# A change to a kernel

A Trainium2 kernel in raw Bass. Each change is traced through the code before it is run; then its result is given, and at the end why.

## The inputs

From the reference program:

~~~python
D_MODEL = 1024
BATCH = 1
SEQ = 256
DEPTH = 2
N_MIXERS = 2
N_HEADS = 8
HEAD_DIM = D_MODEL // N_HEADS
ATTN_WIDTH = N_HEADS * HEAD_DIM
BLOCK = 256
TOPK_BLOCKS = 3
QUERY_CHUNK = 32
CONV_WIDTH = 3
D_FF = int(math.ceil((8 * D_MODEL / 3) / 256) * 256)
N_ATTN_LAYERS = (DEPTH + 1) // 2
N_CONV_LAYERS = DEPTH // 2
EPS = 1e-6
N_A_LAYERS = DEPTH // 2
N_B_LAYERS = DEPTH - N_A_LAYERS
MIX_W = D_MODEL
MEM_LEN = 256
MEM_HEADS = 4
MEM_HEAD_DIM = 64
MEM_W = MEM_HEADS * MEM_HEAD_DIM
SEQ_MIX_W = MIX_W - MEM_W
HGRN_EXPAND = 128
HGRN_HEADS = SEQ_MIX_W // HGRN_EXPAND
HGRN_DK = HGRN_EXPAND
HGRN_DV = SEQ_MIX_W // HGRN_HEADS
HGRN_CHUNK = 64
SB_HEAD_DIM = 64
SB_HEADS = SEQ_MIX_W // SB_HEAD_DIM
SB_BLOCK = 128
A_IN_W = 4 * SEQ_MIX_W + MEM_W
B_IN_W = SEQ_MIX_W + MEM_W
N_GROUPS = 4
EXPERTS_PER_GROUP = 4
N_EXPERTS = N_GROUPS * EXPERTS_PER_GROUP
TOP_K_IN_GROUP = 2
D_EXPERT = 256
DEEPNORM_ALPHA = (2 * DEPTH) ** 0.25
DEEPNORM_BETA = (8 * DEPTH) ** -0.25
def setup_inputs(seed=0):
    out = dict(first_inputs(seed))
    for name, value in second_inputs(seed + 1).items():
        if name != "x":
            out[name + "_2"] = value
    return out
def setup_inputs(seed=0):
    import zlib
    import numpy as np
    out = dict(_drawn_inputs(seed))
    spreads = {}
    factors = {'norm_mix': 3.464,
     'norm_ffn': 4.515,
     'q_gain': 8.0,
     'k_gain': 8.0,
     'mem_2': 3.461,
     'a_gnorm_2': 8.0,
     'w_mem_kv_2': 2.999,
     'b_group_2': 8.0,
     'b_router_2': 8.0}
    for name, (base, spread) in spreads.items():
        noise = np.random.default_rng([zlib.crc32(name.encode()), seed]).standard_normal(out[name].shape)
        drawn = base * np.exp(spread * noise) if base else spread * noise
        out[name] = __import__('jax').numpy.asarray(drawn.astype(out[name].dtype))
    for name, factor in factors.items():
        out[name] = (out[name] * factor).astype(out[name].dtype)
    return out
~~~

## The kernel

This version passes the check below. Parts that the changes do not touch are left out, as marked.

~~~python
import math
from contextlib import ExitStack, contextmanager
import concourse.bass as bass
from concourse import mybir
F32 = mybir.dt.float32
F32R = mybir.dt.float32r
U8 = mybir.dt.uint8
I32 = mybir.dt.int32
ALU = mybir.AluOpType
ACT = mybir.ActivationFunctionType
AX = mybir.AxisListType
P = 128
S = 256
TT = S // P
D = 1024
KT = D // P
NC = 512
UK = 4
RAW = 6
SPL = 3
DEPTH = 2
# ... lines 22 to 25 left out
NEXP = 16
GRP = 4
OVER = GRP - 1
NTILE = NEXP + OVER
# ... lines 30 to 32 left out
EPS = 1e-6
LN_EPS = 1e-5
ALPHA = (2 * DEPTH) ** 0.25
SLOT0 = 1024.0
class Count:
    def __init__(self, sem):
        self.sem, self.n, self.per, self.it = sem, 0, 0, None
    def value(self, ahead=0):
        return self.n + ahead if self.it is None else self.it * self.per + (self.n + ahead)
    def up(self, by=1):
        self.n += by
        return self.value()
# ... lines 45 to 73 left out
def build(nc, A, out):
    ctx = ExitStack()
    with ctx:
        def sb(name, shape, dt=F32):
            return ctx.enter_context(nc.sbuf_tensor(name, shape, dt))
        def sem(name):
            return ctx.enter_context(nc.semaphore(name))
        raw = [sb(f"raw{i}", [P, UK, NC]) for i in range(RAW)]
        wh = [sb(f"w_high{i}", [P, UK, NC], F32R) for i in range(SPL)]
        wl = [sb(f"w_low{i}", [P, UK, NC], F32R) for i in range(SPL)]
        xs = sb("x_rows", [P, TT, D])
# ... lines 85 to 88 left out
        mem_h, mem_l = (nc.alloc_sbuf_tensor_at(name, [P, KT, S], F32R, offset=features_at + i * KT * S * 4)
# ... lines 90 to 93 left out
        W = sb("scratch", [P, 41 * 256])
# ... lines 95 to 109 left out
        st = sb("stats", [P, 65])
# ... lines 111 to 130 left out
        lnv = W[:, 0:8 * 256].rearrange("p (g n) -> p g n", g=2)
# ... lines 132 to 150 left out
        ps = ctx.enter_context(nc.psum_tensor("ps", [P, 8, 512], F32))
# ... lines 152 to 158 left out
        row_loaded = sem("row_loaded")
# ... lines 160 to 165 left out
        h_split = sem("h_split")
        l_split = sem("l_split")
        unit_used = sem("unit_used")
        act_step = sem("act_step")
        dve_step = sem("dve_step")
# ... lines 171 to 177 left out
        root_ready = sem("root_ready")
        stat_ready = sem("stat_ready")
        x0_ready = sem("x0_ready")
        row0_ready = sem("row0_ready")
# ... lines 182 to 191 left out
        x_ready = sem("x_ready")
# ... lines 193 to 243 left out
        sel_turns = sem("sel_turns")
        turns_taken = sem("turns_taken")
        turn_high = sem("turn_high")
        y_high = sem("y_high")
        y_low = sem("y_low")
        y_half = sem("y_half")
        scaled0 = sem("scaled0")
        scattered = sem("scattered")
        scores_cleared = sem("scores_cleared")
# ... lines 253 to 258 stand in the diff
        used_until = PLAN["end"]
        first_rows = [cring[:, 0, :, :].rearrange("p k n -> p (k n)"), cring[:, 1, :, :].rearrange("p k n -> p (k n)"),
                      W[:, 16 * 256:24 * 256], W[:, 24 * 256:32 * 256], Z[:, :], FT[:, 8:16, :].rearrange("p k t -> p (k t)"),
                      FT[:, 0:8, :].rearrange("p k t -> p (k t)"), cring[:, 1, :, :].rearrange("p k n -> p (k n)")]
        silu_wide = W[:, 32 * 256:33 * 256].rearrange("p (k m) -> p k m", k=KT)
        mod_rows = FT[:, 0:2, :].rearrange("p a t -> p (a t)")
        levels_in = FT[:, 16:20, :].rearrange("p a t -> p (a t)")
        def layer0_acc(c):
            return accw[:, c - 4 if c < 6 else c - 2, :]
        def mod(which):
# ... lines 269 to 277 left out
        def moba_wave(w):
# ... lines 279 to 284 left out
            return dict(heads=heads, w=3 * P, spans=((0, P), (P, 3 * P)), turns=((0, 0), (P, P), (2 * P, 2 * P)),
                        blk=2 * w, nb=2, rows=P, turned=[two_rows(x) for x in (W[:, 20 * 256:24 * 256], W[:, 16 * 256:20 * 256], spare, W[:, 20 * 256:24 * 256])],
                        prob=[two_rows(spare), tv[:, :, NC:2 * NC], two_rows(Z[:, 0:1024]), two_rows(Z[:, 1024:2048])][w])
        def mem_wave(l, w):
            heads = []
            for a in range(2):
                r = slice(64 * a, 64 * a + 64)
# ... lines 292 to 296 left out
            places = [W[:, o * 256:o * 256 + 1024].rearrange("p (a c) -> p a c", a=2) for o in (16, 20)] if l else \
                [FT[:, 12:16, :].rearrange("p (a k) t -> p a (k t)", a=2), tv[:, :, 0:NC]]
# ... lines 299 to 351 left out
        def _(sp):
            xr = A["x"].rearrange("b (t p) d -> p (b t) d", p=P)
            wa = A["w_ada"][0].rearrange("(k p) n -> p k n", p=P)
            def first_ada(k):
                sp.dma_start(first_rows[k], wa[:, k, 0:4 * NC]).then_inc(ada_first[k], 16)
# ... lines 357 to 359 left out
            sp.dma_start(xs[:, :, :], xr).then_inc(x_loaded, 16)
# ... lines 361 to 364 left out
            hsp, lsp = Count(h_split), Count(l_split)
            n = [0]
            def load(src_a, src_b, dst_a, dst_b, j=0):
                u = n[0] + j
                slot = u % RAW
                if u >= RAW or hsp.it is not None:
                    sp.wait_ge(h_split, hsp.up())
                    sp.wait_ge(l_split, lsp.up())
                sp.dma_start(dst_a(raw[slot]), src_a).then_inc(raw_loaded[slot], 16)
                sp.dma_start(dst_b(raw[slot]), src_b).then_inc(raw_loaded[slot], 16)
# ... lines 375 to 490 left out
            xrd = Count(x_ready)
# ... lines 492 to 497 left out
        def _(pool):
            used = Count(ada_used)
# ... lines 500 to 519 left out
            xrd = Count(x_ready)
# ... lines 521 to 550 left out
            def apply_rows(turns):
                pool.wait_ge(x_ready, xrd.up())
                pool.wait_ge(xt_ready, 4 * turns - 4)
                first = {7: 1, 9: GRP + 1}
# ... lines 555 to 583 left out
        def _(act):
            step = Count(act_step)
            hsp, used = Count(h_split), Count(unit_used)
# ... lines 587 to 589 left out
            def split(j=0, waited=False):
                u = n[0] + j
                if u >= LIMIT:
                    return
                w = widths.get(u, NC)
                loaded = 32 * (u // RAW + 1)
                act.wait_ge(raw_loaded[u % RAW], loaded if hsp.it is None else hsp.it * 32 + loaded)
                if u >= SPL and not waited:
                    act.wait_ge(unit_used, used.up())
                act.activation(wh[u % SPL][:, :, 0:w], raw[u % RAW][:, :, 0:w], ACT.Copy).then_inc(h_split, 1)
                hsp.up()
# ... lines 601 to 605 left out
            rtr, xrd, x0r = Count(root_ready), Count(x_ready), Count(x0_ready)
            evac = Count(lin_evac)
            eps_col = {EPS: st[:, 60:61], LN_EPS: st[:, 61:62]}
            stat = Count(stat_ready)
# ... lines 610 to 612 left out
            def root_table():
                act.activation(st[:, 63:64], st[:, 60:61], ACT.Sqrt).then_inc(act_step, 1)
                act.wait_ge(act_step, step.up())
            sc0 = Count(scaled0)
            def ln_stats():
                root_table()
                act.wait_ge(stat_ready, stat.up())
                act.activation(st[:, 2:3], st[:, 57:58], ACT.Sqrt, bias=eps_col[LN_EPS]).then_inc(root_ready, 1)
                act.wait_ge(root_ready, rtr.up())
            def ln_rest(scale0=True):
                if scale0:
                    act.wait_ge(stat_ready, stat.up())
                    act.activation(xs[:, 0, :], xs[:, 0, :], ACT.Identity, bias=st[:, 6:7], scale=st[:, 4:5]).then_inc(scaled0, 1)
                    act.wait_ge(scaled0, sc0.up())
                act.wait_ge(stat_ready, stat.up())
                act.activation(st[:, 3:4], st[:, 59:60], ACT.Sqrt, bias=eps_col[LN_EPS]).then_inc(root_ready, 1)
                act.wait_ge(root_ready, rtr.up())
# ... lines 630 to 637 left out
            def rms_quarters():
                for a in range(2):
                    for t in range(TT):
                        c = slice(a * NC, (a + 1) * NC)
                        last = a == t == 1
# ... lines 643 to 736 left out
            def exps(waves, banks, w):
                act.wait_ge(nmax_ready, nmx.up())
                for a in range(2):
                    for t, (c0, c1) in enumerate(waves[w]["spans"]):
                        c = 4 * (w % 2) + 2 * a + t
                        i = act.activation(waves[w]["prob"][:, a, c0:c1], score_banks(w, banks)[:, a, c0:c1], ACT.Exp,
                                           bias=st[:, 8 + c:9 + c], accum_out=st[:, 16 + c:17 + c])
# ... lines 744 to 999 left out
            def root_logs(a):
                act.wait_ge(sq_sum, sqs.up())
                act.activation(two_heads(kd, a), ps[:, a, :].rearrange("p (b t) -> p b t", t=S), ACT.Ln, bias=eps_col[EPS],
                               scale=1.0 / P).then_inc(act_step, 1)
# ... lines 1004 to 1032 left out
            def moe(ph, scale, shift):
# ... lines 1034 to 1075 left out
                def over_in():
                    act.wait_ge(over_gathered, ovg.up())
                    for k in range(KT):
                        i = act.activation(in_windows[:, GRP, k, :], ps[:, 4 + k // 4, (k % 4) * P:(k % 4 + 1) * P], ACT.Identity,
                                           bias=shift[:, k:k + 1], scale=scale[:, k:k + 1])
# ... lines 1081 to 1089 left out
                def y_out(w):
                    act.wait_ge(unit_used, PLAN[ph] + 3 * (GRP * w + GRP - 1) + 5)
# ... lines 1092 to 1125 left out
                act.wait_ge(unit_used, PLAN[ph] + 3 * NTILE)
# ... lines 1127 to 1132 left out
            act.wait_ge(x_ready, xrd.up())
# ... lines 1134 to 1136 left out
            act.wait_ge(unit_used, PLAN["mem1"] + 2)
            mem_out_of(1)
            def kv_done(c):
                act.wait_ge(unit_used, PLAN["kv"] + 2 * c + 2)
            zr, lr, lar, ar = Count(s_ready), Count(l_ready), Count(la_ready), Count(a_ready)
            zr.n = len(MOBA) + len(MEM[0]) + len(MEM[1])
            def sb_abs(w):
                act.wait_ge(s_ready, zr.up())
                act.activation(sb_buf(w), sb_scores(w), ACT.Abs).then_inc(act_step, 1)
                act.wait_ge(act_step, step.up())
            def sb_exp(w):
                act.activation(sb_buf(w), sb_buf(w), ACT.Exp, scale=-1.0).then_inc(act_step, 1)
                act.wait_ge(act_step, step.up())
            def sb_log(w):
                act.activation(sb_buf(w), sb_buf(w), ACT.Ln, bias=1.0).then_inc(l_ready, 1)
# ... lines 1152 to 1157 left out
            features(18, 2, ACT.Copy, last=False, scale=64 ** -0.5)
# ... lines 1159 to 1171 left out
            features(0, 4, ACT.Copy, scale=64 ** -0.5)
# ... lines 1173 to 1178 left out
            features(4, 2, ACT.Copy, last=False, scale=64 ** -0.5)
# ... lines 1180 to 1196 left out
                    act.wait_ge(a_ready, ar.up())
                if i >= 3:
                    head_out(sb_out(i - 3), hh[:, i - 3, :])
                if i == 5:
                    act.activation(hh[:, HG:HG + 2, :], FT[:, 18:20, :], ACT.Copy).then_inc(hh_ready, 1)
                    hhr.up()
                if i == 6:
                    ahead(PLAN["wo2"])
            ahead(PLAN["wo2"] + 2)
            router_high()
# ... lines 1207 to 1214 stand in the diff
            hsp, lsp = Count(h_split), Count(l_split)
            n = [0]
            LIMIT = PLAN["end"]
            widths = narrow_units()
            def split(j=0):
                u = n[0] + j
                if u >= LIMIT:
                    return
                w = widths.get(u, NC)
                dve.wait_ge(h_split, hsp.up())
                dve.tensor_tensor(wl[u % SPL][:, :, 0:w], raw[u % RAW][:, :, 0:w],
                                             wh[u % SPL][:, :, 0:w].bitcast(F32), ALU.subtract).then_inc(l_split, 1)
                lsp.up()
            def ahead(upto):
                while n[0] < upto + SPL:
                    split()
                    n[0] += 1
            rtr, xrd, x0r = Count(root_ready), Count(x_ready), Count(x0_ready)
# ... lines 1233 to 1237 left out
            dve.memset(st[:, 61:62], LN_EPS).then_inc(dve_step, 1)
# ... lines 1239 to 1265 left out
            dve.tensor_scalar(scol[:, :], scol[:, :], 1.0, None, ALU.add).then_inc(dve_step, 1)
            dve.wait_ge(dve_step, step.up())
            dve.reciprocal(scol[:, :], scol[:, :]).then_inc(dve_step, 1)
# ... lines 1269 to 1290 left out
            def mod_cols(layer, which, bank):
# ... lines 1292 to 1296 left out
                dve.tensor_tensor(modB[:, o], m[:, 0:8], b[:, 0:8], ALU.add).then_inc(dve_step, 1)
                dve.wait_ge(dve_step, step.up())
                dve.tensor_tensor(modA[:, o], m[:, 8:16], b[:, 8:16], ALU.add).then_inc(dve_step, 1)
                dve.wait_ge(dve_step, step.up())
                dve.scalar_tensor_tensor(modA[:, o], modA[:, o], 1.0, gain, ALU.add, ALU.mult).then_inc(mod_taken, 1)
                dve.wait_ge(mod_taken, mtk.up())
            def mod_gate(g, bank):
                dve.wait_ge(mod_sums, msum.up())
                dve.tensor_tensor(gb[:, g, :], ps[:, bank:bank + 2, :].rearrange("p a b -> p (a b)"), gb[:, g, :], ALU.add).then_inc(mod_taken, 1)
                dve.wait_ge(mod_taken, mtk.up())
            def rms_apply():
                dve.wait_ge(root_ready, rtr.up())
                dve.reciprocal(st[:, 4:6], st[:, 2:4]).then_inc(dve_step, 1)
                dve.wait_ge(dve_step, step.up())
                dve.tensor_scalar(tv[:, 0, :], xs[:, 0, :], st[:, 4:5], None, ALU.mult).then_inc(dve_step, 1)
                dve.wait_ge(dve_step, step.up())
                dve.tensor_scalar(tv[:, 1, :], xs[:, 1, :], st[:, 5:6], None, ALU.mult).then_inc(xn_ready, 1)
                dve.wait_ge(xn_ready, xn.up())
            def rms_halves(between=None):
                for t in range(TT):
                    dve.wait_ge(root_ready, rtr.up())
                    dve.reciprocal(st[:, 4 + t:5 + t], st[:, 2 + t:3 + t]).then_inc(dve_step, 1)
                    dve.wait_ge(dve_step, step.up())
                    dve.tensor_scalar(tv[:, t, :], xs[:, t, :], st[:, 4 + t:5 + t], None, ALU.mult).then_inc(xn_ready, 1)
# ... lines 1321 to 1323 left out
                dve.wait_ge(xn_ready, xn.value())
            def bank_k(g):
                return ps[:, 4 + g, :].rearrange("p (k t) -> p k t", k=2)
            def low(g, bank=4):
                dve.wait_ge(hh_ready, hhr.up())
                dve.tensor_tensor(hl[:, 2 * g:2 * g + 2, :], bank_k(g + bank - 4),
                                            hh[:, 2 * g:2 * g + 2, :].bitcast(F32), ALU.subtract).then_inc(h_ready, 1)
                hr.up()
            def transposed_mod(scale, shift):
# ... lines 1333 to 1341 left out
                dve.wait_ge(v_ready, v.value())
# ... lines 1343 to 1367 left out
            r0r = Count(row0_ready)
# ... lines 1369 to 1442 left out
            def add_gated(g, after):
                for a in range(2):
                    for t in range(TT):
# ... lines 1446 to 1454 left out
                        last = a == t == 1
# ... lines 1456 to 1595 left out
            for m in (1, 2, 4, 8, 16, 32):
                pairs = block_decay(m).rearrange("p h (b c) -> p h b c", c=2)
                dve.tensor_tensor(block_decay(2 * m), pairs[:, :, :, 0], pairs[:, :, :, 1],
                                  ALU.add).then_inc(sums_ready if m == 32 else dve_step, 1)
# ... lines 1600 to 1639 left out
            dve.tensor_tensor(hl[:, HG:HG + 2, :], FT[:, 18:20, :], hh[:, HG:HG + 2, :].bitcast(F32), ALU.subtract).then_inc(ol_ready, 1)
# ... lines 1641 to 1653 left out
            def outs_low(a):
                dve.wait_ge(hh_ready, hhr.up())
                dve.tensor_tensor(two_heads(hl, a), two_heads(sfx, a), two_heads(hh, a).bitcast(F32), ALU.subtract).then_inc(ol_ready, 1)
# ... lines 1657 to 1664 left out
            stat = Count(stat_ready)
            lnd, r1r, x0s, x1s = Count(ln_applied), Count(row1_ready), Count(x0_summed), Count(x1_summed)
            rwc, rwlr = Count(rw_high), Count(rw_low)
            def router_gain(layer):
                dve.wait_ge(row_loaded, (208, 336)[layer])
# ... lines 1670 to 1674 left out
                if layer == 0:
                    dve.wait_ge(small_loaded, 32)
                    dve.scalar_tensor_tensor(slot_tri[:, :], ident[:, :], SLOT0, mstrict[:, 0:P], ALU.mult, ALU.add).then_inc(dve_step, 1)
                    step.up()
                    dve.tensor_tensor(join[:, :], ident[0:40, 0:20], ident[0:40, 20:40], ALU.add).then_inc(dve_step, 1)
                    step.up()
            def router_low():
                dve.wait_ge(rw_high, rwc.up())
                dve.tensor_tensor(rwl, rw_gained, rwh.bitcast(F32), ALU.subtract).then_inc(rw_low, 1)
                rwlr.up()
            def post_norm(after, last=False):
# ... lines 1686 to 1688 left out
                def quarter(t, a):
                    if t == a == 1:
                        if scattered_rows:
                            dve.wait_ge(row1_ready, r1r.up())
                        else:
                            dve.wait_ge(unit_used, PLAN[after])
                    elif a or scattered_rows:
                        dve.wait_ge(row0_ready, r0r.up())
                    else:
                        dve.wait_ge(unit_used, PLAN[after] - 2)
                    x = xs[:, t, a * NC:(a + 1) * NC]
                    done, count = ((dve_step, step), (x1_summed if t else x0_summed, x1s if t else x0s))[a]
                    dve.scalar_tensor_tensor(x, x, ALPHA, ps[:, 4 + 2 * t + a, :], ALU.mult, ALU.add).then_inc(done, 1)
                    dve.wait_ge(done, count.up())
                def quarter_stats(t, a):
                    o = 32 + 12 * t + 6 * a
                    dve.bn_stats(st[:, o:o + 6], xs[:, t, a * NC:(a + 1) * NC]).then_inc(dve_step, 1)
                    step.up()
                def token_stats(t):
                    dve.wait_ge(dve_step, step.value())
                    dve.bn_aggr(st[:, 56 + 2 * t:58 + 2 * t], st[:, 32 + 12 * t:44 + 12 * t]).then_inc(stat_ready, 1)
                    dve.wait_ge(stat_ready, stat.up())
                def token_terms(t):
                    dve.wait_ge(root_ready, rtr.up())
                    dve.reciprocal(st[:, 4 + t:5 + t], st[:, 2 + t:3 + t]).then_inc(dve_step, 1)
                    dve.wait_ge(dve_step, step.up())
                    dve.scalar_tensor_tensor(st[:, 6 + t:7 + t], st[:, 56 + 2 * t:57 + 2 * t], -1.0, st[:, 4 + t:5 + t], ALU.mult, ALU.mult).then_inc(stat_ready, 1)
                    stat.up()
                def router_terms():
                    base = rt[:, 928:948]
                    dve.wait_ge(router_shift, rsum.value(1))
                    dve.tensor_tensor(base, ps[:, 6, 20:40], rbias, ALU.add).then_inc(dve_step, 1)
                    dve.wait_ge(stat_ready, stat.value())
                    dve.wait_ge(dve_step, step.up())
                    for t in range(TT):
                        dve.scalar_tensor_tensor(rt[:, 960 + 20 * t:980 + 20 * t], ps[:, 6, 0:20], st[:, 6 + t:7 + t], base, ALU.mult, ALU.add) \
# ... lines 1725 to 1734 stand in the diff
                quarter(0, 1)
                quarter_stats(0, 1)
                token_stats(0)
                if not scattered_rows:
                    token_terms(0)
                quarter(1, 1)
                if after == "kv":
# ... lines 1742 to 1759 stand in the diff
                    router_terms()
                    xrd.up()
                    return
                ahead(PLAN["mem1"])
                dve.wait_ge(root_ready, rtr.up())
                dve.reciprocal(st[:, 5:6], st[:, 3:4]).then_inc(dve_step, 1)
                dve.wait_ge(dve_step, step.up())
                dve.tensor_scalar(xs[:, 1, :], xs[:, 1, :], st[:, 58:59], st[:, 5:6], ALU.subtract, ALU.mult).then_inc(x_ready, 1)
                dve.wait_ge(x_ready, xrd.up())
# ... lines 1769 to 1777 left out
            def sort_in():
                dve.wait_ge(router_sums, rsum.up())
                dve.tensor_copy(router_out, ps[0:40, 5, 0:S]).then_inc(sums_out, 1)
                dve.wait_ge(router_turned, rsum.value())
                for t in range(TT):
                    dve.scalar_tensor_tensor(lg[:, 20 * t:20 * t + 20], ps[:, 3, 20 * t:20 * t + 20], st[:, 4 + t:5 + t],
                                             rt[:, 960 + 20 * t:980 + 20 * t], ALU.mult, ALU.add).then_inc(dve_step, 1)
                    step.up()
                dve.wait_ge(dve_step, step.value())
# ... lines 1787 to 1796 left out
                dve.tensor_tensor(g3(ex), g3(lg), mx.unsqueeze(2).to_broadcast([P, 10, 4]), ALU.subtract).then_inc(router_ready, 1)
                dve.wait_ge(router_ready, rin.up())
                def rows_rest(i):
                    ks = slice(UK * i, UK * i + UK)
                    dve.tensor_tensor(rows_l[i], x_parts[:, ks, :, :], rows_h[:, ks, :, :].bitcast(F32), ALU.subtract).then_inc(rows_low, 1)
# ... lines 1802 to 1805 left out
                sums, in_least = ps[:, 3, 80:140].rearrange("p (r c) -> p r c", c=NEXP + GRP), rt[:, 840:888].rearrange("p (r e) -> p r e", r=3)
                of_least, others = rt[:, 896:908].rearrange("p (r g) -> p r g", r=3), by_tile(rt[:, 912:920])
                dve.wait_ge(pos_ready, psr.up())
                dve.scalar_tensor_tensor(g3(negs), g3(sums[:, 2, 0:NEXP]), -4.0, group_ids[:, 24:28].unsqueeze(1).to_broadcast([P, GRP, 4]),
                                         ALU.mult, ALU.add).then_inc(dve_step, 1)
# ... lines 1811 to 1815 left out
                dve.tensor_tensor(in_least, sums[:, :, 0:NEXP], least.unsqueeze(1).to_broadcast([P, 3, NEXP]), ALU.mult).then_inc(dve_step, 1)
                done()
                dve.tensor_reduce(of_least, in_least.rearrange("p r (g e) -> p r g e", e=4), AX.X, ALU.add).then_inc(dve_step, 1)
                done()
                dve.tensor_tensor(others, sums[:, 0:TT, NEXP:NEXP + GRP], of_least[:, 0:TT, :], ALU.subtract).then_inc(dve_step, 1)
                done()
                dve.tensor_tensor(others, others, of_least[:, TT:TT + 1, :].to_broadcast([P, TT, GRP]), ALU.add).then_inc(dve_step, 1)
# ... lines 1823 to 1834 left out
                dve.wait_ge(sel_ready, sel.value())
# ... lines 1836 to 1838 left out
            def over_selection():
# ... lines 1840 to 1842 left out
                dve.tensor_scalar(over, over, -float(P), None, ALU.add).then_inc(dve_step, 1)
# ... lines 1844 to 1847 left out
            def over_start():
                many, base, last, at = rt[:, 352:356], rt[:, 360:361], rt[:, 361:362], rt[:, 468:484]
                behind, three, four = rt[:, 364:367], rt[:, 368:371], rt[:, 372:376]
                dve.tensor_reduce(many, g3(negs), AX.X, ALU.add).then_inc(dve_step, 1)
# ... lines 1852 to 1858 left out
                dve.tensor_reduce(last, at, AX.X, ALU.max).then_inc(dve_step, 1)
# ... lines 1860 to 1864 left out
                dve.tensor_scalar(three, group_ids[:, 28:28 + OVER], base, None, ALU.add).then_inc(dve_step, 1)
                done()
                dve.tensor_scalar(behind, three, last, None, ALU.is_ge).then_inc(dve_step, 1)
                done()
                dve.tensor_tensor(three, three, behind, ALU.add).then_inc(dve_step, 1)
# ... lines 1870 to 1872 left out
                dve.wait_ge(over_ready, ovr.value())
                gate = slot_gate[:, NEXP:NTILE]
                dve.tensor_tensor(three, four[:, 1:4], four[:, 0:3], ALU.subtract).then_inc(dve_step, 1)
# ... lines 1876 to 1878 left out
                dve.tensor_tensor(gate, three, four[:, 0:3], ALU.add).then_inc(dve_step, 1)
# ... lines 1880 to 1883 left out
            def best_two():
# ... lines 1885 to 1889 left out
                dve.tensor_reduce(g3(beaten), pairs.rearrange("p g j i -> p g i j"), AX.X, ALU.add).then_inc(dve_step, 1)
                done()
                dve.tensor_reduce(g3(beats), pairs, AX.X, ALU.add).then_inc(dve_step, 1)
                done()
                dve.tensor_tensor(beats, beats, beaten, ALU.subtract).then_inc(dve_step, 1)
# ... lines 1895 to 1897 left out
            def gates():
                sums = rt[:, 256:266]
                dve.wait_ge(exp_ready, exr.up())
                dve.tensor_reduce(sums, g3(ex), AX.X, ALU.add).then_inc(dve_step, 1)
# ... lines 1902 to 1904 left out
                dve.tensor_reduce(mx, g3(best), AX.X, ALU.add).then_inc(dve_step, 1)
                done()
                dve.reciprocal(mx, mx).then_inc(dve_step, 1)
                done()
                dve.reciprocal(sums, sums).then_inc(dve_step, 1)
                done()
                share = by_tile(rt[:, 272:280])
                dve.tensor_tensor(share, group_hot, by_tile(sums)[:, :, 0:1].to_broadcast([P, TT, GRP]), ALU.mult).then_inc(dve_step, 1)
# ... lines 1913 to 1919 left out
            def gates_in():
# ... lines 1921 to 1923 left out
                dve.tensor_reduce(rt[:, 372:376], ps[:, 3, 128:128 + NEXP].rearrange("p (g e) -> p e g", e=4), AX.X, ALU.add).then_inc(dve_step, 1)
                done()
            moes = [0]
            def moe(ph, scale, shift):
                def window_in(w, ks=slice(0, KT)):
                    dve.wait_ge(window_high, whi.up())
                    dve.tensor_tensor(window_h(hl, w)[:, ks, :], in_windows[:, w, ks, :], window_h(hh, w)[:, ks, :].bitcast(F32),
                                      ALU.subtract).then_inc(window_ready, 1)
# ... lines 1932 to 1937 left out
                def low_part():
                    dve.wait_ge(ah_ready, ahr.up())
                    dve.tensor_tensor(al[:, :, 0:P], ps[:, 1, 0:S].rearrange("p (k s) -> p k s", k=2),
                                      ah[:, :, 0:P].bitcast(F32), ALU.subtract).then_inc(a_split, 1)
                    asp.up()
                def y_out(w):
                    dve.wait_ge(y_high, yhi.up())
                    dve.tensor_tensor(window_h(hl, w), ps[:, 2:4, :].rearrange("p a (k s) -> p (a k) s", s=P),
                                      window_h(hh, w).bitcast(F32), ALU.subtract).then_inc(y_low, 1)
# ... lines 1947 to 1950 left out
                for k in (2, 3):
                    i = dve.tensor_scalar(in_windows[:, 0:2, k, :], gather_bank(k).rearrange("p (w s) -> p w s", w=2),
                                          scale[:, k:k + 1], shift[:, k:k + 1], ALU.mult, ALU.add)
                i.then_inc(shared_windows, 1)
                window_in(0, slice(0, UK))
                ahead(PLAN[ph] - 1)
                window_in(0, slice(UK, KT))
# ... lines 1958 to 1964 left out
                split()
                n[0] += 2
                moes[0] += 2
                for c in range(1, NTILE):
                    w, e = divmod(c, GRP)
                    low_part()
                    if c == 1:
                        split(-1)
                    split()
                    product(c)
                    split(1)
                    if e == 0:
                        y_out(w - 1)
                    if c < NTILE - 1:
                        split(2)
                    n[0] += 3
                    if c == 3:
                        over_start()
# ... lines 1983 to 1994 stand in the diff
            transposed_mod(*ln_cols(1, 0))
            lr, spr = Count(l_ready), Count(sp_ready)
            rr, lar = Count(rest_ready), Count(la_ready)
            def sb_soft(w):
                nb = sb_buf(w)
                diagonal = nb.rearrange("p a (c t) -> p a c t", c=3)[:, :, 0:3:2, :]
                dve.wait_ge(l_ready, lr.up())
                dve.scalar_tensor_tensor(nb, sb_scores(w), 0.0, nb, ALU.max, ALU.add).then_inc(dve_step, 1)
                dve.wait_ge(dve_step, step.up())
                dve.tensor_tensor(diagonal, diagonal, mstrict[:, 0:P].unsqueeze(1).unsqueeze(1).to_broadcast([P, 2, 2, P]),
                                  ALU.mult).then_inc(sp_ready, 1)
                dve.wait_ge(sp_ready, spr.up())
            def sb_logs(w):
                dve.wait_ge(rest_ready, rr.up())
                dve.scalar_tensor_tensor(sb_buf(w), sb_scores(w), 0.0, nstrict.unsqueeze(1).to_broadcast([P, 2, 384]),
                                         ALU.min, ALU.add).then_inc(la_ready, 1)
# ... lines 2011 to 2023 left out
            for i in range(2, SBH // 2 + 3):
# ... lines 2025 to 2030 left out
                if i == 6:
                    dve.wait_ge(hh_ready, hhr.up())
                    dve.tensor_tensor(hl[:, HG:HG + 2, :], FT[:, 18:20, :], hh[:, HG:HG + 2, :].bitcast(F32), ALU.subtract).then_inc(ol_ready, 1)
# ... lines 2034 to 2037 left out
            post_norm("end", last=True)
        @block.tensor
        def _(pe):
            lsp, used = Count(l_split), Count(unit_used)
            n = [0]
            def mm3(o, h1, l1, h2, l2, start, stop):
                pe.matmul(o, h1, h2, start=start, stop=False, skip_group_check=True)
                pe.matmul(o, h1, l2, start=False, stop=False, skip_group_check=True)
                return pe.matmul(o, l1, h2, start=False, stop=stop, skip_group_check=True)
            def unit_rows(u, bank, k0, w, first, last, rows0=False, fresh=()):
                pe.wait_ge(l_split, lsp.up())
                for t in range(TT):
                    for k in range(UK):
                        tok = slice(t * P, (t + 1) * P)
# ... lines 2052 to 2056 left out
                    if rows0 and t == 0:
                        i.then_inc(row0_ready, 1)
                        r0r.up()
                i.then_inc(unit_used, 1)
# ... lines 2061 to 2064 left out
            def unit_features(u, b0, nb, k0, first, last, fresh=False, x=(hh, hl)):
                for b in range(nb):
                    o = ps[:, b0 + b // 2, (b % 2) * S:(b % 2 + 1) * S]
                    for k in range(UK):
                        bank_of_h(fresh and b == 0, k)
                        c0 = 0
                        cs = slice(c0 + b * P, c0 + (b + 1) * P)
# ... lines 2072 to 2074 left out
            evac, r0r = Count(lin_evac), Count(row0_ready)
            lin, flip = [0], [0]
            def chunk(kind, w=NC, fresh=False, between=None):
# ... lines 2078 to 2080 left out
                for q in range(2):
                    if kind == "rows":
                        unit_rows(n[0], lambda t: ps[:, pair + t, :], UK * q, w, q == 0, q == 1)
                    else:
                        pe.wait_ge(l_split, lsp.up())
                        unit_features(n[0], pair, w // P, UK * q, q == 0, q == 1, fresh).then_inc(unit_used, 1)
# ... lines 2087 to 2091 left out
            hr, xrd = Count(h_ready), Count(x_ready)
# ... lines 2093 to 2178 left out
            def scores(waves, banks, w):
                for a, m in enumerate(waves[w]["heads"]):
                    bank = score_banks(w, banks)[:, a, :]
                    for c0, c1, x, y in m["scores"]:
                        i = pe.matmul(bank[:, c0:c1], x, y, start=True, stop=not m["masked"], skip_group_check=True)
                        if m["masked"]:
                            i = pe.matmul(bank[:, c1 - P:c1], ident[:, :], mcausal[:, :], start=False, stop=True,
                                          skip_group_check=True)
# ... lines 2187 to 2212 left out
            def mixed_chunk(pair, after_unit):
                pe.wait_ge(lin_evac, evac.up())
                for q in range(2):
                    pe.wait_ge(l_split, lsp.up())
                    unit_features(n[0], pair, 2, UK * q, q == 0, q == 1)
                    for t in range(TT):
                        for k in range(UK):
                            tok = slice(t * P, (t + 1) * P)
# ... lines 2221 to 2228 left out
            def half_rows(bank, k0, t, first, last):
                if t == 0:
                    pe.wait_ge(l_split, lsp.up())
                u, tok = n[0] % SPL, slice(t * P, (t + 1) * P)
# ... lines 2233 to 2276 left out
            def head_rows(c, q):
                pe.wait_ge(l_split, lsp.up())
                u = n[0] % SPL
                for t in range(TT):
                    tok = slice(t * P, (t + 1) * P)
# ... lines 2282 to 2332 left out
            def ffn(ph, chunks, fresh=True, before_last=None, with_mem=False):
                def gate_up(j, fresh=False):
                    for q in range(2):
                        pe.wait_ge(l_split, lsp.up())
                        u = n[0] + j + q
                        for t in range(TT):
                            for k in range(UK):
                                bank_of_h(fresh and t == 0, k)
                                tok = slice(t * P, (t + 1) * P)
                                i = mm3(ps[:, t, :], hh[:, UK * q + k, tok], hl[:, UK * q + k, tok],
                                        wh[u % SPL][:, k, :], wl[u % SPL][:, k, :], q == 0 and k == 0, q == 1 and k == UK - 1)
                        i.then_inc(unit_used, 1)
# ... lines 2345 to 2353 left out
                def down(j, first, last):
                    pe.wait_ge(a_split, asp.up())
                    pe.wait_ge(l_split, lsp.up())
# ... lines 2357 to 2359 left out
                    for t, k, h in order:
                        tok = slice(t * P, (t + 1) * P)
# ... lines 2362 to 2364 left out
                        if last and k == 1 and not t == h == 1:
                            i.then_inc(row0_ready, 1)
                            r0r.up()
                    i.then_inc(unit_used, 1)
# ... lines 2369 to 2412 left out
            for c in range(6):
# ... lines 2414 to 2418 left out
                elif c == 3:
# ... lines 2420 to 2422 left out
            for q in range(2):
                pe.wait_ge(h_ready, hr.up())
                for c in range(2):
                    unit_rows(n[0], lambda t: ps[:, 4 + 2 * t + c, :], UK * q, NC, q == 0, q == 1, c == q == 1)
# ... lines 2427 to 2433 left out
            def mem_block(q, b, pair):
                if b == 0:
                    pe.wait_ge(l_split, lsp.up())
                u, tok = n[0] % SPL, slice((b - 2) * P, (b - 1) * P)
                for k in range(UK):
                    m_h, m_l, w_h, w_l = mem_h[:, UK * q + k, :], mem_l[:, UK * q + k, :], wh[u][:, k, :], wl[u][:, k, :]
                    first, last = q == k == 0 and b % 2 == 0, q == 1 and k == UK - 1
                    if b < 2:
                        cs = slice(b * P, (b + 1) * P)
                        i = mm3(ps[:, pair, b * S:(b + 1) * S], w_h[:, cs], w_l[:, cs], m_h, m_l, first, last)
                    else:
                        i = mm3(ps[:, pair + 1, (b - 2) * S:(b - 1) * S], m_h[:, tok], m_l[:, tok], w_h[:, 256:512], w_l[:, 256:512], first, last)
                if b == 3:
                    i.then_inc(unit_used, 1)
# ... lines 2448 to 2453 stand in the diff
            pe.wait_ge(x_ready, 4)
            transposes(xs, range(4))
            for b in range(4):
                mem_block(1, b, 2)
            flip[0] = 1
            chunk("features", fresh=True)
            chunk("features", between=lambda: mem_scores(0, 14))
            chunk("features", between=lambda: mem_turns(0, 0))
            mem_turns(0, 1)
            mixed_chunk(2, lambda w: mem_outs(0, w))
# ... lines 2464 to 2466 left out
            def gate_block(i):
# ... lines 2468 to 2470 left out
                if b == 0:
                    if q == 0:
                        pe.wait_ge(lin_evac, evac.up())
                    pe.wait_ge(l_split, lsp.up())
                u, cs = n[0] % SPL, slice(b * P, (b + 1) * P)
                o = ps[:, (0 if c else 2) + b // 2, (b % 2) * S:(b % 2 + 1) * S]
                for k in range(UK):
                    j = mm3(o, wh[u][:, k, cs], wl[u][:, k, cs], hh[:, UK * q + k, :], hl[:, UK * q + k, :],
                            q == 0 and k == 0 and b % 2 == 0, q == 1 and k == UK - 1)
                if b == blocks - 1:
                    j.then_inc(unit_used, 1)
                    used.up()
# ... lines 2483 to 2488 left out
            for l in range(9):
                for u in range(2):
# ... lines 2491 to 2494 left out
                    elif l >= 1:
                        pe.wait_ge(lev_taken, levt.up())
                    o = level_bank(l, u)
                    for j in range(3):
                        h = 3 * u + j
                        if l < 8:
                            for t in range(TT):
                                tok = slice(t * P, (t + 1) * P)
                                c = (j % 2) * S + t * P
                                i = pe.matmul(ps[:, o + j // 2, c:c + P], kk[:, h, tok], (qd if l else q)[:, h, tok], start=True, stop=True)
# ... lines 2505 to 2512 left out
                    elif piece < 14:
# ... lines 2514 to 2521 left out
            for h in range(HG):
# ... lines 2523 to 2526 left out
                pe.matmul(o[:, 0:P], v0, scD[:, h, 0:P], start=True, stop=True, skip_group_check=True)
                pe.matmul(o[:, P:S], v0, scX[:, h, :], start=True, stop=False, skip_group_check=True)
                i = pe.matmul(o[:, P:S], v1, scD[:, h, P:S], start=False, stop=True, skip_group_check=True)
# ... lines 2530 to 2533 left out
                    pe.wait_ge(lin_evac, lin[0])
                    head_squares(0)
            head_squares(1)
            keep_busy(3, 3)
            head_squares(2)
            keep_busy(4, 3)
            out_rows(fresh=True)
            sc0 = Count(scaled0)
            x0s, x1s = Count(x0_summed), Count(x1_summed)
# ... lines 2543 to 2550 stand in the diff
                    if t:
                        pe.wait_ge(x_ready, count)
                    else:
                        pe.wait_ge(scaled0, sc0.up())
                        pe.wait_ge(x1_summed, x1s.value())
                    for g in (0, 2, 1, 3):
                        for k in range(2):
                            c = (2 * g + k) * P
                            i = pe.transpose(ps[:, 4 + g, k * S + t * P:k * S + (t + 1) * P], xs[:, t, c:c + P], ident[:, :])
# ... lines 2560 to 2562 left out
                    if t == 0:
                        mem_block(1, 0, 0)
                for b in range(1, 4):
                    mem_block(1, b, 0)
            def turn_sums():
                for t in range(TT):
                    pe.wait_ge(x1_summed if t else x0_summed, (x1s if t else x0s).up())
                    for g in range(4):
                        for k in range(2):
                            c = (2 * g + k) * P
                            i = pe.transpose(ps[:, g, k * S + t * P:k * S + (t + 1) * P], xs[:, t, c:c + P], ident[:, :])
# ... lines 2574 to 2576 left out
            def router():
                pe.wait_ge(rw_low, rwlr.up())
                for k in range(KT):
                    i = pe.matmul(ps[:, 6, 0:40], ones[:, :], rw_both[:, k, :], start=k == 0, stop=k == KT - 1, skip_group_check=True)
                i.then_inc(router_shift, 1)
                for k in range(KT):
                    bank_of_h(True, k)
                    pe.matmul(ps[0:40, 5, 0:S], rwr[:, k, :], hh[:, k, :], start=k == 0, stop=False, skip_group_check=True)
                    i = pe.matmul(ps[0:20, 5, 0:S], rwh[:, k, :], hl[:, k, :], start=False, stop=k == KT - 1, skip_group_check=True)
# ... lines 2586 to 2588 left out
                pe.wait_ge(sums_out, rsum.value())
                for t in range(TT):
                    i = pe.matmul(ps[:, 3, 20 * t:20 * t + 20], router_out[:, t * P:(t + 1) * P], join[:, :], start=True, stop=True,
                                  skip_group_check=True)
# ... lines 2593 to 2597 left out
            thi, ylo, sct, r1r = (Count(x) for x in (turn_high, y_low, scattered, row1_ready))
            def moe():
                all_ones = ones[:, :]
                def sort_in():
                    pe.matmul(ps[:, 2, 0:P], all_ones, slot_tri[:, :], start=True, stop=True, skip_group_check=True)
# ... lines 2603 to 2606 left out
                    pe.matmul(p0, slot_tri[:, :], c0, start=True, stop=False, skip_group_check=True)
                    pe.matmul(p1, all_ones, c0, start=False, stop=False, skip_group_check=True)
                    pe.matmul(both, all_ones, c0, start=False, stop=False, skip_group_check=True)
# ... lines 2610 to 2670 left out
                def gate_up(c):
                    w = c // GRP
                    for q in range(2):
                        if c % GRP == 0 and (q == 0 or c == 0):
                            pe.wait_ge(window_ready, wrd.up())
                        pe.wait_ge(l_split, lsp.up())
# ... lines 2677 to 2689 left out
                def down(c):
                    first, last = c % GRP == 0, c % GRP == GRP - 1 or c == NTILE - 1
# ... lines 2692 to 2770 left out
            def sb_outs(w):
# ... lines 2772 to 2774 left out
                for a in range(2):
# ... lines 2776 to 2778 left out
                    j = pe.matmul(o[:, P:S], tv[:, 1, 64 * h:64 * h + 64], nb[:, S:S + P], start=False, stop=True,
                                  skip_group_check=True)
# ... lines 2781 to 2848 left out
~~~

## The check

Each version is built for the chip and then run in the instruction-level simulator with its race detector on. The run must end, and the outputs must be finite and agree with the reference within bounds. A version can fail by a data race, a semaphore race, a deadlock, NaN or inf, wrong values, a read of memory that it has not written, or a refusal by the build. The simulator fills memory that was never written with NaN and refuses most reads of bytes that still belong to an earlier tile.

## Change 1, to the kernel above

~~~diff
--- before.py
+++ after.py
@@ -253,6 +253,8 @@
         late_taken = sem("late_taken")
         row1_ready = sem("row1_ready")
         x0_summed = sem("x0_summed")
+        last_row = sem("last_row")
+        last_mean = sem("last_mean")
         x1_summed = sem("x1_summed")
         mem_kept = [nc.dram_tensor(f"mem_kept_{name}", [P, KT, S], F32, kind="Internal").ap() for name in ("high", "low")]
         block = ctx.enter_context(nc.Block())
@@ -1207,8 +1209,27 @@
             ahead(PLAN["wo2"] + 3)
             expert_norm()
             moe("moe1", *ln_cols(0, 1))
-            ln_stats()
-            ln_rest(False)
+            root_table()
+            sums, means = st[:, 32:34], st[:, 34:36]
+            junk = raw[0][:, 0:2, :].rearrange("p k n -> p (k n)")
+            for a in range(2):
+                half = slice(a * NC, (a + 1) * NC)
+                act.wait_ge(last_row, a + 1)
+                act.activation(junk[:, half], xs[:, 0, half], ACT.Identity, accum_out=sums[:, a:a + 1]).then_inc(act_step, 1)
+                act.wait_ge(act_step, step.up())
+                if a:
+                    act.activation(means[:, 1:2], sums[:, 1:2], ACT.Identity, bias=means[:, 0:1], scale=-1.0 / D).then_inc(last_mean, 1)
+                    act.wait_ge(last_mean, 1)
+                else:
+                    act.activation(means[:, 0:1], sums[:, 0:1], ACT.Copy, scale=-1.0 / D).then_inc(act_step, 1)
+                    act.wait_ge(act_step, step.up())
+            act.activation(junk, xs[:, 0, :], ACT.Square, bias=means[:, 1:2], accum_out=st[:, 36:37]).then_inc(act_step, 1)
+            act.wait_ge(act_step, step.up())
+            act.activation(st[:, 2:3], st[:, 36:37], ACT.Sqrt, bias=eps_col[LN_EPS], scale=1.0 / D).then_inc(root_ready, 1)
+            act.wait_ge(root_ready, rtr.up())
+            act.wait_ge(stat_ready, stat.up())
+            act.activation(st[:, 3:4], st[:, 59:60], ACT.Sqrt, bias=eps_col[LN_EPS]).then_inc(root_ready, 1)
+            act.wait_ge(root_ready, rtr.up())
         @block.vector
         def _(dve):
             step = Count(dve_step)
@@ -1725,10 +1746,40 @@
                             .then_inc(dve_step, 1)
                         step.up()
                     dve.wait_ge(dve_step, step.value())
+                def last_rows():
+                    for t in range(TT):
+                        for a in range(2):
+                            x = xs[:, t, a * NC:(a + 1) * NC]
+                            if t == 0:
+                                dve.wait_ge(row0_ready, r0r.value(2 * a + 1))
+                            elif a:
+                                dve.wait_ge(row1_ready, r1r.up())
+                            dve.scalar_tensor_tensor(x, x, ALPHA, ps[:, 4 + 2 * t + a, :], ALU.mult, ALU.add) \
+                                .then_inc(dve_step if t else last_row, 1)
+                            if t:
+                                dve.wait_ge(dve_step, step.up())
+                    quarter_stats(1, 0)
+                    quarter_stats(1, 1)
+                    token_stats(1)
+                    dve.wait_ge(row_loaded, 368)
+                    dve.wait_ge(last_mean, 1)
+                    for t in range(TT):
+                        x = xs[:, t, :]
+                        mean = st[:, 58:59] if t else st[:, 35:36]
+                        dve.scalar_tensor_tensor(x, x, mean, lnv[:, 0, :], ALU.subtract if t else ALU.add, ALU.mult).then_inc(dve_step, 1)
+                        dve.wait_ge(dve_step, step.up())
+                        dve.wait_ge(root_ready, rtr.up())
+                        dve.reciprocal(st[:, 4 + t:5 + t], st[:, 2 + t:3 + t]).then_inc(dve_step, 1)
+                        dve.wait_ge(dve_step, step.up())
+                        dve.scalar_tensor_tensor(x, x, st[:, 4 + t:5 + t], lnv[:, 1, :], ALU.mult, ALU.add).then_inc(x_ready, 1)
+                        dve.wait_ge(x_ready, xrd.up())
                 if not scattered_rows:
                     ahead(PLAN[after] - 2)
                     router_gain(0 if after == "moe0" else 1)
                     router_low()
+                if last:
+                    last_rows()
+                    return
                 for t in range(TT):
                     quarter(t, 0)
                     quarter_stats(t, 0)
@@ -1742,18 +1793,6 @@
                     token_terms(0)
                 quarter_stats(1, 1)
                 token_stats(1)
-                if last:
-                    dve.wait_ge(row_loaded, 368)
-                    for t in range(TT):
-                        x = xs[:, t, :]
-                        dve.scalar_tensor_tensor(x, x, st[:, 56 + 2 * t:57 + 2 * t], lnv[:, 0, :], ALU.subtract, ALU.mult).then_inc(dve_step, 1)
-                        dve.wait_ge(dve_step, step.up())
-                        dve.wait_ge(root_ready, rtr.up())
-                        dve.reciprocal(st[:, 4 + t:5 + t], st[:, 2 + t:3 + t]).then_inc(dve_step, 1)
-                        dve.wait_ge(dve_step, step.up())
-                        dve.scalar_tensor_tensor(x, x, st[:, 4 + t:5 + t], lnv[:, 1, :], ALU.mult, ALU.add).then_inc(x_ready, 1)
-                        dve.wait_ge(x_ready, xrd.up())
-                    return
                 if not scattered_rows:
                     transposed_plain(0)
                     token_terms(1)
@@ -1983,12 +2022,12 @@
                     if e == 2 and w < GRP:
                         window_in(w + 1)
                 low_part()
-                split(-1)
                 for h in range(2):
                     dve.wait_ge(y_high, yhi.up())
                     dve.tensor_tensor(window_h(hl, GRP)[:, 4 * h:4 * h + 4, :], ps[:, 2 + h, :].rearrange("p (k s) -> p k s", s=P),
                                       window_h(hh, GRP)[:, 4 * h:4 * h + 4, :].bitcast(F32), ALU.subtract).then_inc(y_low, 1)
                     ylo.up()
+                split(-1)
             post_norm("moe0")
             moe("moe0", *ln_cols(0, 0))
             post_norm("kv")
@@ -2448,6 +2487,32 @@
                     used.up()
                     n[0] += 1
                     lin[0] += q
+            def mem_first():
+                pe.wait_ge(h_split, lsp.value(1))
+                u = n[0] % SPL
+                for b in range(4):
+                    for k in range(UK):
+                        cs, tok = slice(b * P, (b + 1) * P), slice((b - 2) * P, (b - 1) * P)
+                        first = k == 0 and b % 2 == 0
+                        if b < 2:
+                            o = ps[:, 0, b * S:(b + 1) * S]
+                            pe.matmul(o, wh[u][:, k, cs], mem_h[:, k, :], start=first, stop=False, skip_group_check=True)
+                            pe.matmul(o, wh[u][:, k, cs], mem_l[:, k, :], start=False, stop=False, skip_group_check=True)
+                        else:
+                            o = ps[:, 1, (b - 2) * S:(b - 1) * S]
+                            pe.matmul(o, mem_h[:, k, tok], wh[u][:, k, 256:512], start=first, stop=False, skip_group_check=True)
+                            pe.matmul(o, mem_l[:, k, tok], wh[u][:, k, 256:512], start=False, stop=False, skip_group_check=True)
+                pe.wait_ge(l_split, lsp.up())
+                for b in range(4):
+                    for k in range(UK):
+                        cs, tok = slice(b * P, (b + 1) * P), slice((b - 2) * P, (b - 1) * P)
+                        if b < 2:
+                            i = pe.matmul(ps[:, 0, b * S:(b + 1) * S], wl[u][:, k, cs], mem_h[:, k, :], start=False, stop=False, skip_group_check=True)
+                        else:
+                            i = pe.matmul(ps[:, 1, (b - 2) * S:(b - 1) * S], mem_h[:, k, tok], wl[u][:, k, 256:512], start=False, stop=False, skip_group_check=True)
+                i.then_inc(unit_used, 1)
+                used.up()
+                n[0] += 1
             pe.wait_ge(lin_evac, evac.up())
             for b in range(4):
                 mem_block(0, b, 2)
@@ -2543,8 +2608,7 @@
             def after_norm(count):
                 pe.wait_ge(mem_back, 32)
                 pe.wait_ge(lin_evac, evac.up())
-                for b in range(4):
-                    mem_block(0, b, 0)
+                mem_first()
                 x0s.up()
                 x1s.up()
                 for t in range(TT):
~~~

### Trace

1. The hunks, in order.
- Semaphores `last_row` and `last_mean` are added.
- ACT tail: `ln_stats()` and `ln_rest(False)` give way to inline work. It touches `st[:, 32:37]`, `st[:, 2:4]`, `raw[0]` as `junk`, `xs[:, 0, :]`, `last_row`, `last_mean`, `root_ready` and `stat_ready`.
- DVE `post_norm`: `last_rows()` is added and used when `last`. It touches `xs`, PSUM banks 4 to 7, `row0_ready`, `row1_ready`, `dve_step` and `x_ready`.
- DVE: the old `if last:` block is removed.
- DVE `moe`: `split(-1)` moves behind the last two `y_low` increments.
- PE: `mem_first` is added (banks 0 and 1, `h_split`, `l_split`, `unit_used`), and `after_norm` calls it in place of four `mem_block(0, b, 0)`.

2. New semaphores. `last_row` is incremented by DVE only, on the two t = 0 writes, and ACT waits for 1 and 2. `last_mean` is incremented once, by the a = 1 mean activation; ACT and DVE both wait for 1. Neither is cleared or met by a second source, so the values are unambiguous.

3. ACT sums. For a = 0, `act.wait_ge(last_row, 1)` follows DVE's write of `xs[:, 0, 0:512]`. For a = 1 the wait for 2 follows the write of the second half. The sums land in `st[:, 32]` and `st[:, 33]`. Column 34 gets -sum0/1024; column 35 gets -sum1/1024 plus column 34, which is minus the mean. Each producer is waited for by `act_step` or `last_mean` before its reader. `Square` with bias column 35 and accumulator column 36 gives the sum of squared deviations; `Sqrt` with `scale=1.0 / D` and the epsilon bias gives the deviation. The arithmetic is right.

4. Do these columns collide with DVE's statistics? `o = 32 + 12 * t + 6 * a` gives 44:50 and 50:56 for t = 1, and the aggregate goes to 58:60. In the last norm t = 0 has no `bn_stats`, so 32:37 are free of concurrent use among the printed lines.

5. Is `junk` in `raw[0]` safe? Units end at `PLAN["end"]`, and ACT has waited `unit_used, PLAN[ph] + 3 * NTILE` in `moe`. A used unit implies that its low split was done, hence that DVE's read of the raw slot is over. `raw[0][:, 0:2, :]` is 2 × 512 fp32 and flattens to 1024, the width of `xs[:, 0, :]`. The half writes and the whole write are separated by `act_step` waits on the same engine. No fault there.

6. DVE waits for the PSUM rows. The old order was quarter(0,0), (1,0), (0,1), each with one `r0r.up()`, then (1,1) on `row1_ready`. So increments 1, 2, 3 stand for these three. The new loop waits `r0r.value(1)` for (0,0) and `r0r.value(3)` for (0,1). Quarter (1,0) has no wait but comes after value 3, which covers increment 2; (1,1) waits `row1_ready`. All four quarters are covered. The PE lines that increment here are left out; the counts are taken from the removed code.

7. Counter balance at the end. `stat_ready`: DVE now increments once, by `token_stats(1)`, and ACT waits once. `root_ready`: ACT increments twice, DVE waits twice. `x_ready`: two increments, as before. `x0_summed` and `x1_summed` are no longer incremented in the last norm; the printed PE waits on them stand in `after_norm` and `turn_sums`, whose calls are left out. No cyclic wait appears: ACT's `Square` and first root need only DVE's first two writes, and its second root needs `stat_ready`, which DVE gives before waiting for `last_mean`.

8. Who reads `xs[:, 0, :]` when DVE normalises it in place? On ACT, in queue order:
`act.activation(means[:, 1:2], ...).then_inc(last_mean, 1)`
`act.wait_ge(last_mean, 1)`
`act.activation(junk, xs[:, 0, :], ACT.Square, ...).then_inc(act_step, 1)`.
On DVE:
`dve.wait_ge(last_mean, 1)`, then for t = 0 `dve.scalar_tensor_tensor(x, x, mean, lnv[:, 0, :], ...)` with `x = xs[:, t, :]`.
The output of that instruction is all 1024 columns of `xs[:, 0, :]`. ACT's `Square` reads the same 1024 columns. Both instructions start from `last_mean` = 1.

9. Could something else order them? ACT to DVE: completion of `Square` is signalled on `act_step`, which this DVE code does not wait for. The next signal, `root_ready` after `Sqrt`, is waited for by DVE only after the in-place write has been issued and its own `dve_step` has been met. The waits in front are `row_loaded, 368`, a DMA count, and DVE's own `stat_ready`. DVE to ACT: `Square` waits for nothing later than `last_mean`; ACT's `stat_ready` wait comes after it. The architecture page of the Trainium skill states that engines are independent processors and that unsynchronised access to the same memory is a hazard. The read and the write are unordered on every schedule. If the write overtakes the read, the variance is computed from values already shifted and multiplied by the gain.

10. Did the removed code have this read? ACT then read only `st[:, 57:58]` and `st[:, 59:60]` for the roots, so DVE's early in-place product was harmless. The new `Square` is the added reader. For t = 1 ACT still reads only column 59, so that row has no such conflict.

11. The moved `split(-1)`. DVE has n = PLAN + 5 at c = 1, and n = PLAN + 5 + 51 = PLAN + 56 at c = 18. It splits 56 and 57, then n becomes 59. The last `split(-1)` is unit PLAN + 58, two past the last expert unit, 56. The final `y_high` needs no later low split than that of unit 56, so moving it makes no cycle. After moe1 the unit reaches `LIMIT` and returns.

12. `mem_first`. `h_split` is awaited at `lsp.value(1)`, the count of the unit about to be used, and `l_split` at the same count before `wl` is read. b = 0, k = 0 starts bank 0; b = 1 finds clear bits and overwrites; b = 2 starts bank 1 and b = 3 overwrites. The low pass adds everywhere, and `mem_block(1, ...)` then accumulates without a start. This matches the flag rules of the Trainium skill's PSUM page. The three products equal those of `mm3`, only regrouped. `unit_used`, `used` and `n` move by one, and `lin[0]` by q = 0, as before.

13. Weighing. The PE rewrite and the moved split hold. The in-place write of `xs[:, 0, :]` against the `Square` read of the same bytes is ordered by nothing, and it does not depend on timing for the race detector to see. Wrong values could follow from it but would be met later. The forecast is a data race between ScalarE and VectorE in the last norm.

Verdict before the run: it fails with a data race (chance of passing: 4 in 100).

### Result

The version failed with a data race.

~~~text
RaceCondition: Single-core race (core 0)
WRITE(x_rows) without proper synchronization with prior op READ(x_rows) which is Activation instruction #713, but this WRITE is only synchronized with Activation instructions through #712.
Prior Instruction I-2904 : ACT Activation wait:S[last_mean]>=1 out=[dt.float32@raw0_set:[[2048, 128], [1, 1024]], dt.float32@stats_set+36:[[65, 128], [1, 1]]] in=[dt.float32@x_rows_set:[[2048, 128], [1, 1024]], dt.float32@stats_set+35:[[65, 128], [1, 1]], 1, 0] func=ActivationFunctionType.Square  update:S[act_step]++1
Current Instruction I-5136 : DVE TensorScalarPtr wait:S[last_mean]>=1 out=[dt.float32@x_rows_set:[[2048, 128], [1, 1024]]] in=[dt.float32@x_rows_set:[[2048, 128], [1, 1024]], dt.float32@stats_set+35:[[65, 128], [1, 1]], dt.float32@scratch_set:[[10496, 128], [1, 1024]]] op0=AluOpType.add reverse0=False op1=AluOpType.mult reverse1=False apply_transpose=False is_tensor_scalar_addr=False is_scalar_tensor_tensor=True is_tensor_tensor_scan=False negate_second_output=False  update:S[dve_step]++1
~~~

## Trying a fix

Steps 8 and 9 found it: I-2904 is the `Square` read, Activation #713; I-5136 is DVE's in-place t = 0 write, synchronized only through #712, the mean activation. The write needs `Square`'s completion, so `Square` must supply a second `last_mean` increment and DVE wait for 2.

~~~diff
--- before.py
+++ after.py
@@ -1224,6 +1224,6 @@
                     act.activation(means[:, 0:1], sums[:, 0:1], ACT.Copy, scale=-1.0 / D).then_inc(act_step, 1)
                     act.wait_ge(act_step, step.up())
-            act.activation(junk, xs[:, 0, :], ACT.Square, bias=means[:, 1:2], accum_out=st[:, 36:37]).then_inc(act_step, 1)
-            act.wait_ge(act_step, step.up())
+            act.activation(junk, xs[:, 0, :], ACT.Square, bias=means[:, 1:2], accum_out=st[:, 36:37]).then_inc(last_mean, 1)
+            act.wait_ge(last_mean, 2)
             act.activation(st[:, 2:3], st[:, 36:37], ACT.Sqrt, bias=eps_col[LN_EPS], scale=1.0 / D).then_inc(root_ready, 1)
             act.wait_ge(root_ready, rtr.up())
@@ -1763,5 +1763,5 @@
                     token_stats(1)
                     dve.wait_ge(row_loaded, 368)
-                    dve.wait_ge(last_mean, 1)
+                    dve.wait_ge(last_mean, 2)
                     for t in range(TT):
                         x = xs[:, t, :]
~~~

DVE's write now follows both the mean and the completed `Square`. ACT's wait for 1 precedes the second increment, so that increment cannot race it. `Square` needs nothing from DVE after `last_row` = 2, so no cycle arises. ACT drops one `act_step` increment together with its `step.up()`, and no later use of that count follows. The remaining risk is a hidden fault in the final values or in left-out lines, which seems small. Chance of passing: 90 in 100.

The patched version passed the check.

The run confirms that the race is gone and that none was hidden behind it; the patched version was not run on a chip. The patch cures the fault. It gives up the overlap of DVE's t = 0 product with `Square`. The t = 1 product also follows the wait, though its row has no such reader; issued before `dve.wait_ge(last_mean, 2)`, it could run beside `Square`, which it could not do in change 1 either, where it followed the t = 0 wait for `root_ready`.

## Why change 1 failed

The rule: a write must be ordered after the earlier reads of the same bytes on another engine. The message states it, and the Trainium skill's architecture page calls unsynchronised access to shared memory a real hazard. On a chip `Square` may read shifted and gain-multiplied values and give a wrong variance; how often was not run. Before the change ACT took its roots from statistics columns and did not read `xs` there.

The trace in hindsight. The forecast was right, by the real cause. Steps 8 and 9 decided it.

Step 10 has a false detail: "ACT then read only `st[:, 57:58]` and `st[:, 59:60]`". The roots also read their bias `st[:, 61:62]`, and `root_table` reads `st[:, 60:61]`. None lies in `xs`, so the conclusion stands.

Step 6 rested on unseen PE increments, and on `scattered_rows` being true in the last norm, which no printed line shows. It also says that "the counts are taken from the removed code". The diff removes no `quarter` line; the counts come from the `quarter` code, which stays and which the last norm now bypasses. Step 11 rested on left-out lines before the tile loop, and its `LIMIT` claim on unprinted `PLAN` values. The patched version leaves `junk`, the row waits, the moved `split(-1)` and `mem_first` untouched, and it passed. This settles those doubts for the simulator.

To carry over. When a change adds a read of a buffer that another engine overwrites, check that the overwrite is ordered after the completion of the last such read, not only after an earlier result such as the mean.
